# A change to a kernel

A Trainium2 kernel in raw Bass. Each change is traced through the code before it is run; then its result is given, and at the end why.

## The inputs

From the reference program:

~~~python
D_MODEL = 1024
BATCH = 1
SEQ = 512
DEPTH = 2
N_MEM = 256
N_EVEN = (DEPTH + 1) // 2
N_ODD = DEPTH // 2
ALPHA = (2.0 * DEPTH) ** 0.25
BETA = (8.0 * DEPTH) ** -0.25
LN_EPS = 1e-5
NEG = -1e30
POOL_WIDTH = D_MODEL // 2
POOL_WINDOWS = (2, 4, 8, 16)
POOL_GROUP = POOL_WIDTH // len(POOL_WINDOWS)
NSA_HEADS = 8
NSA_KV_HEADS = 2
NSA_HEAD_DIM = (D_MODEL // 2) // NSA_HEADS
NSA_GROUP = NSA_HEADS // NSA_KV_HEADS
CMP_BLOCK = 32
CMP_STRIDE = 16
SEL_BLOCK = 64
SEL_COUNT = 16
WINDOW = 512
Q_BLOCK = 128
N_BRANCH = 3
FORCE_SCORE = 1e4
ROPE_THETA = 500000.0
ROT_DIM = NSA_HEAD_DIM // 4
Q_WIDTH = NSA_HEADS * NSA_HEAD_DIM
KV_WIDTH = NSA_KV_HEADS * NSA_HEAD_DIM
GATE_WIDTH = NSA_HEADS * N_BRANCH
EVEN_SPLITS = (POOL_WIDTH, Q_WIDTH, GATE_WIDTH) + (KV_WIDTH,) * (2 * N_BRANCH)
EVEN_IN_WIDTH = sum(EVEN_SPLITS)
RNN_WIDTH = 1280
RNN_BLOCKS = 10
RNN_BLOCK_W = RNN_WIDTH // RNN_BLOCKS
CONV_WIDTH = 4
LRU_C = 8.0
X_HEADS = 4
X_HEAD_DIM = D_MODEL // X_HEADS
~~~

The reference program's inputs, by name, type and shape:

~~~text
x: float32 [1, 512, 1024]
mem: float32 [1, 256, 1024]
positions: int32 [1, 512]
e_w_in: float32 [1, 1024, 1816]
e_pool_w: float32 [1, 4, 128, 128]
e_pool_scale: float32 [1, 512]
e_cmp_pos_k: float32 [1, 32, 64]
e_cmp_pos_v: float32 [1, 32, 64]
e_cmp_wk: float32 [1, 2048, 64]
e_cmp_wv: float32 [1, 2048, 64]
e_w_out: float32 [1, 1024, 1024]
o_w_in: float32 [1, 1024, 2560]
o_conv_w: float32 [1, 4, 1280]
o_conv_b: float32 [1, 1280]
o_wa: float32 [1, 10, 128, 128]
o_ba: float32 [1, 1280]
o_wx: float32 [1, 10, 128, 128]
o_bx: float32 [1, 1280]
o_lambda: float32 [1, 1280]
o_w_out: float32 [1, 1280, 1024]
x_wq: float32 [2, 1024, 1024]
x_wkv: float32 [2, 1024, 2048]
x_wo: float32 [2, 1024, 1024]
f_w_up: float32 [2, 1024, 5632]
f_w_down: float32 [2, 2816, 1024]
ln_g: float32 [2, 3, 1024]
ln_b: float32 [2, 3, 1024]
~~~

## The kernel

This version passes the check below. Parts that the changes do not touch are left out, as marked.

~~~python
from contextlib import ExitStack
import numpy as np
import concourse.bass as bass
from concourse import mybir
F32 = mybir.dt.float32
F32R = mybir.dt.float32r
BF16 = mybir.dt.bfloat16
I32 = mybir.dt.int32
ALU = mybir.AluOpType
ACT = mybir.ActivationFunctionType
AX = mybir.AxisListType
P = 128
D = 1024
KT = D // P
SEQ = 512
TT = SEQ // P
MEM = 256
MT = MEM // P
DEPTH = 2
ALPHA = (2.0 * DEPTH) ** 0.25
EPS = 1e-5
NEG = -1e30
WINDOWS = (2, 4, 8, 16)
HEADS, KV_HEADS, HD = 8, 2, 64
GROUP = HEADS // KV_HEADS
GATES = HEADS * 3
CMP_BLOCK, CMP_STRIDE = 32, 16
NCMP = (SEQ - CMP_BLOCK) // CMP_STRIDE + 1
ROT = HD // 4
HALF = ROT // 2
RNN = 1280
RT = RNN // P
X_HEADS, X_HD = 4, D // 4
FFN = 2816
FT = FFN // P
PAD = 16
CONV = 4
COLS = 512
BANK = 512
RING = 4
C_ID = 0
C_CAUSAL = C_ID + P
C_PINV = C_CAUSAL + P
C_INVF = C_PINV + 4 * PAD
C_CMASK = C_INVF + HALF
C_ROWOK = C_CMASK + TT * 32
C_END = C_ROWOK + TT
V_POSK, V_POSV = 0, CMP_BLOCK
V_PSCALE = 2 * CMP_BLOCK
V_CONVW = V_PSCALE + 4
V_CONVB = V_CONVW + CONV * RT
V_BA = V_CONVB + RT
V_BX = V_BA + RT
V_LAM = V_BX + RT
V_END = V_LAM + RT
E_Q = 512
E_GATE = 1024
E_KV = E_GATE + GATES
E_KS = E_KV + 256
def shape_constants():
    c = np.zeros((P, C_END), np.float32)
    c[:, C_ID:C_ID + P] = np.eye(P)
    q, k = np.arange(P)[:, None], np.arange(P)[None, :]
    c[:, C_CAUSAL:C_CAUSAL + P] = np.where(k <= q, 0.0, NEG)
    for g, w in enumerate(WINDOWS):
        c[:, C_PINV + g * PAD:C_PINV + (g + 1) * PAD] = 1.0 / np.minimum(np.arange(PAD) + 1, w)
    c[:, C_INVF:C_INVF + HALF] = np.float32(500000.0) ** (-np.arange(HALF, dtype=np.float32) * np.float32(2.0) / np.float32(ROT))
    for t in range(TT):
        ends = np.arange(32) * CMP_STRIDE + CMP_BLOCK - 1
        tok = t * P + np.arange(P)
        c[:, C_CMASK + t * 32:C_CMASK + (t + 1) * 32] = np.where(ends[None, :] <= tok[:, None], 0.0, NEG)
        c[:, C_ROWOK + t] = tok >= CMP_BLOCK - 1
    return c
def plan_groups():
# ... lines 75 to 81 left out
    for l in range(DEPTH):
        if l:
            g += [("oin0", KT, 4, 0), ("oin1", KT, 4, 0), ("ra0", 0, 4, 0), ("ia0", 0, 4, 0)]
            g += [("oin2", KT, 4, 0), ("ra1", 0, 4, 0), ("ia1", 0, 4, 0)]
            g += [("oin3", KT, 4, 0), ("ra2", 0, 2, 0), ("ia2", 0, 2, 0), ("oin4", KT, 4, 0)]
            g += [("oout0", RT, 0, 4), ("oout1", RT, 0, 4)]
        g += [(f"ln{l}0_0", 0, 4, 4), (f"ln{l}0_1", 0, 4, 4)]
        g += [(f"q{l}_0", KT, 4, 0), (f"q{l}_1", KT, 4, 0), (f"xattn{l}", 0, 0, 0)]
# ... lines 90 to 100 left out
PLAN = plan_groups()
INDEX = {name: i for i, (name, _, _, _) in enumerate(PLAN)}
CHUNK0 = {name: sum(k for _, k, _, _ in PLAN[:i]) for name, i in INDEX.items()}
ACT_BEFORE = {name: sum(a for _, _, a, _ in PLAN[:i]) for name, i in INDEX.items()}
DVE_BEFORE = {name: sum(v for _, _, _, v in PLAN[:i]) for name, i in INDEX.items()}
ACT_AFTER = {name: ACT_BEFORE[name] + PLAN[i][2] for name, i in INDEX.items()}
DVE_AFTER = {name: DVE_BEFORE[name] + PLAN[i][3] for name, i in INDEX.items()}
RG_SETS = [(6, 4, "oin0", 0), (2, 4, "oin1", 0), (0, 2, "oin2", 2)]
GATE_SETS = [(8, 2, "oin2"), (4, 4, "oin3"), (0, 4, "oin4")]
Y_ORDER = [first + j for first, tiles, _ in GATE_SETS for j in range(tiles)]
OIN_COL = [2048, 1536, 1024, 512, 0]
BRANCHES = ("sel", "win", "cmp")
UNITS = [u for qb in range(TT) for u in
         [(qb, "cmp", 0, HEADS)] + [(qb, b, hh, 2) for b in ("sel", "win") for hh in range(0, HEADS, 2)]]
GATE_OF = {"cmp": 0, "sel": 1, "win": 2}
def unit_blocks(u):
    qb, b, _, heads = UNITS[u]
    return [(kb, r) for kb in range(1 if b == "cmp" else qb + 1) for r in range(heads)]
PT_BEFORE = [sum((len(unit_blocks(v)) + 3) // 4 for v in range(u)) for u in range(len(UNITS) + 1)]
def hybrid_trunk(nc, a, out):
    ctx = ExitStack()
    with ctx:
        def at(name, shape, dt, offset):
            return nc.alloc_sbuf_tensor_at(name, shape, dt, offset=offset)
        cur = [16512]
        def place(name, shape, dt):
            n = int(np.prod(shape[1:])) * mybir.dt.size(dt)
            o = cur[0]
            cur[0] += (n + 31) // 32 * 32
            return at(name, shape, dt, o), o
        x_res, _ = place("x_res", [P, TT, D], F32)
        fm_hi, _ = place("fm_hi", [P, KT, SEQ], F32R)
        fm_lo, _ = place("fm_lo", [P, KT, SEQ], F32R)
        w_raw, _ = place("w_raw", [P, RING, COLS], F32)
        w_hi, _ = place("w_hi", [P, RING, COLS], F32R)
        w_lo, _ = place("w_lo", [P, RING, COLS], F32R)
        k_mem, _ = place("k_mem", [P, KT, MEM], F32)
        v_mem, o_v = place("v_mem", [P, MT, D], F32)
# ... lines 139 to 160 left out
        G = cur[0]
# ... lines 162 to 196 left out
        R = m0
# ... lines 198 to 209 left out
        ps = ctx.enter_context(nc.psum_tensor("ps", [P, 8, BANK], F32))
        def sem(name):
            return ctx.enter_context(nc.semaphore(name))
        w_landed = [sem(f"w_landed{i}") for i in range(RING)]
        s_x = [sem(f"s_x{t}") for t in range(TT)]
        s_consts, s_mem, s_rows, s_pos = sem("s_consts"), sem("s_mem"), sem("s_rows"), sem("s_pos")
# ... lines 216 to 236 left out
        def chunk_sources():
            def rows(w, k, cols, n):
                return [(w[k * P:(k + 1) * P, cols:cols + n], 0, n)]
            for name, steps, _, _ in PLAN:
                for k in range(steps):
                    kind, n = name.split("_")[0], int(name.split("_")[1]) if "_" in name else 0
                    if name in ("ein0", "ein1"):
                        yield rows(a["e_w_in"][0], k, 512 * int(name[3]), 512)
                    elif name == "ein2":
                        yield rows(a["e_w_in"][0], k, E_KS, 512)
                    elif name == "ein3":
                        yield rows(a["e_w_in"][0], k, E_GATE, GATES + 256)
                    elif name[:4] == "eout":
                        yield rows(a["e_w_out"][0], k, 512 * int(name[4]), 512)
                    elif name[:4] == "oout":
                        yield rows(a["o_w_out"][0], Y_ORDER[k], 512 * int(name[4]), 512)
                    elif name[:3] == "oin":
                        yield rows(a["o_w_in"][0], k, OIN_COL[int(name[3])], 512)
                    elif kind[0] == "k":
                        yield rows(a["x_wkv"][int(kind[1])], k, 512 * n, 512)
                    elif kind[0] == "v":
                        yield rows(a["x_wkv"][int(kind[1])], k, D + 512 * n, 512)
                    elif kind[0] == "q":
                        yield rows(a["x_wq"][int(kind[1])], k, 512 * n, 512)
                    elif kind[:2] == "wo":
                        yield rows(a["x_wo"][int(kind[2])], k, 512 * n, 512)
                    elif kind[:2] == "dn":
                        yield rows(a["f_w_down"][int(kind[2])], k, 512 * n, 512)
                    else:
                        assert kind[:2] == "up", name
                        w = a["f_w_up"][int(kind[2])]
                        yield [(w[k * P:(k + 1) * P, 256 * n:256 * n + 256], 0, 256),
                               (w[k * P:(k + 1) * P, FFN + 256 * n:FFN + 256 * n + 256], 256, 256)]
        CHUNKS = list(chunk_sources())
        LANDS = [0] * RING
        LANDED = []
        for c, pieces in enumerate(CHUNKS):
            LANDS[c % RING] += 16 * len(pieces)
            LANDED.append(LANDS[c % RING])
        WIDTH = [sum(n for _, _, n in pieces) for pieces in CHUNKS]
        TURNED = {}
        for name, steps, na, nd in PLAN:
            if steps == 0 and "attn" not in name:
                TURNED[name] = len(TURNED) + 1
        @block.sync
        def _(sp):
# ... lines 283 to 301 left out
            def weights(first, last):
                for c in range(first, last):
                    if c >= RING:
                        sp.wait_ge(w_split, c - RING + 1)
                    for src, o, n in CHUNKS[c]:
                        sp.dma_start(w_raw[:, c % RING, o:o + n], src).then_inc(w_landed[c % RING], 16)
            def ln_params(l, i):
                sp.dma_start(ln_g[:, :], a["ln_g"][l, i].partition_broadcast(P)).then_inc(s_lnp, 16)
                sp.dma_start(ln_b[:, :], a["ln_b"][l, i].partition_broadcast(P)).then_inc(s_lnp, 16)
            weights(0, CHUNK0["ein1"])
            for half in (0, 1):
                for n, name in enumerate(("e_cmp_wk", "e_cmp_wv")):
# ... lines 314 to 316 left out
            ln_params(0, 0)
            weights(CHUNK0["ein1"], CHUNK0["k0_0"])
            sp.wait_ge(evac_d, DVE_AFTER["to"])
            sp.dma_start(mem_tok[:, :, :], a["mem"][0].rearrange("(t p) d -> p t d", p=P)).then_inc(s_mem, 16)
            weights(CHUNK0["k0_0"], CHUNK0["q0_1"])
            sp.wait_ge(x_ready, TT * 1)
            ln_params(0, 1)
            weights(CHUNK0["q0_1"], CHUNK0["up0_1"])
            sp.wait_ge(x_ready, TT * 2)
            ln_params(0, 2)
            weights(CHUNK0["up0_1"], CHUNK0["oin1"])
            sp.wait_ge(x_ready, TT * 3)
            sp.dma_start(w_gates[:, 0, :, :], a["o_wa"][0].rearrange("h i j -> i h j")).then_inc(s_wgates, 16)
            sp.dma_start(w_gates[:, 1, :, :], a["o_wx"][0].rearrange("h i j -> i h j")).then_inc(s_wgates, 16)
            sp.dma_start(posb[:, :], a["positions"][0].partition_broadcast(P)).then_inc(s_posb, 16)
            weights(CHUNK0["oin1"], CHUNK0["oout0"])
            sp.wait_ge(filled, TURNED["ia2"])
            ln_params(1, 0)
            weights(CHUNK0["oout0"], CHUNK0["q1_1"])
            sp.wait_ge(x_ready, TT * 4)
            ln_params(1, 1)
            weights(CHUNK0["q1_1"], CHUNK0["up1_1"])
            sp.wait_ge(x_ready, TT * 5)
            ln_params(1, 2)
            weights(CHUNK0["up1_1"], len(CHUNKS))
            for t in range(TT):
                sp.wait_ge(x_ready, TT * 5 + t + 1)
# ... lines 344 to 346 left out
        def _(pool):
            for c in range(len(CHUNKS)):
                s, n = c % RING, WIDTH[c]
                pool.wait_ge(w_rounded, c + 1)
                nc.gpsimd.tensor_tensor(w_lo[:, s, :n], w_raw[:, s, :n], w_hi[:, s, :n].bitcast(F32),
                                        ALU.subtract).then_inc(w_split, 1)
        def group_filled(eng, name):
            if PLAN[INDEX[name]][1]:
                eng.wait_ge(w_used, CHUNK0[name] + PLAN[INDEX[name]][1])
            else:
                eng.wait_ge(filled, TURNED[name])
        def probs_of(u, r):
            n = 32 if UNITS[u][1] == "cmp" else SEQ
            return probs[:, u % 2, r * n:(r + 1) * n]
        def bank(name, j):
            return ps[:, 4 * (INDEX[name] % 2) + j, :]
        def fm_target(tile_hi, name, j):
            t, k = 2 * int(name[-1] if name != "tm" else 0) + j // 2, 4 * (j % 2)
            return tile_hi[:, k:k + 4, t * P:(t + 1) * P]
        def quarter(p):
            return p.rearrange("p (k s) -> p k s", s=P)
        @block.tensor
        def _(pe):
            def begin(name):
                i = INDEX[name]
                if i >= 2:
                    before = PLAN[i - 2][0]
                    evacuated(before)
                return 4 * (i % 2)
            def evacuated(name):
                if ACT_AFTER[name]:
                    pe.wait_ge(evac_a, ACT_AFTER[name])
                if DVE_AFTER[name]:
                    pe.wait_ge(evac_d, DVE_AFTER[name])
            def passes(outp, k, steps, w, x, w_first):
                for n, (i, j) in enumerate(((0, 0), (0, 1), (1, 0))):
                    lhsT, rhs = (w[i], x[j]) if w_first else (x[j], w[i])
                    last = nc.tensor.matmul(outp, lhsT, rhs, start=(k == 0 and n == 0),
                                            stop=(k == steps - 1 and n == 2))
                return last
            def turn(out_, in_, n=P):
                return nc.tensor.transpose(out_, in_, ident[0:n, 0:n])
            def turn_tokens(name, tok, tiles):
                b0 = begin(name)
                for i, t in enumerate(tiles):
                    for k in range(KT):
                        last = turn(ps[:, b0 + 2 * i + k // 4, (k % 4) * P:(k % 4 + 1) * P], tok[:, t, k * P:(k + 1) * P])
                last.then_inc(filled, 1)
            fm = (fm_hi, fm_lo)
            mem = (mem_hi, mem_lo)
            def product(name, act, tokens, feature_major, col0=(0, P, 2 * P, 3 * P), ready=None, order=None):
                b0, steps = begin(name), PLAN[INDEX[name]][1]
                hi, lo = act
                for k in range(steps):
                    c = CHUNK0[name] + k
                    s, n = c % RING, WIDTH[c]
                    pe.wait_ge(w_split, c + 1)
                    if ready:
                        ready(k)
                    kk = order[k] if order else k
                    nb = len(col0) if feature_major else tokens // P
                    for j in range(nb):
                        if feature_major:
                            w = [w_[:, s, col0[j]:col0[j] + P] for w_ in (w_hi, w_lo)]
                            last = passes(ps[:, b0 + j, :tokens], k, steps, w, (hi[:, kk, :], lo[:, kk, :]), True)
                        else:
                            x = [x_[:, kk, j * P:(j + 1) * P] for x_ in (hi, lo)]
                            last = passes(ps[:, b0 + j, :n], k, steps, (w_hi[:, s, :n], w_lo[:, s, :n]), x, False)
# ... lines 415 to 473 left out
            def scores(u):
# ... lines 475 to 481 left out
                for hh in range(h0, h0 + heads):
                    half = slice((hh % 2) * HD, (hh % 2 + 1) * HD)
                    q, g, bank_ = qT[half, hh // 2, qb * P:(qb + 1) * P], hh // GROUP, b0 + hh % 2
                    if b == "cmp":
                        c0 = (hh // 2) * 32
                        last = nc.tensor.matmul(ps[:, bank_, c0:c0 + NCMP], q, kcT[half, g, :], start=False, stop=True,
                                                skip_group_check=True)
                    else:
                        n = (qb + 1) * P
                        nc.tensor.matmul(ps[:, bank_, :n], q, kT[half, BRANCHES.index(b), g, :n], start=True, stop=False,
# ... lines 492 to 495 left out
            def turn_probs(u):
                qb, b, h0, heads = UNITS[u]
                pe.wait_ge(exped, u + 1)
                blocks = unit_blocks(u)
                n = NCMP if b == "cmp" else P
                for j in range(0, len(blocks), 4):
                    i = PT_BEFORE[u] + j // 4
                    if i >= 2:
                        pe.wait_ge(pt_d, i - 1)
                    for jj, (kb, r) in enumerate(blocks[j:j + 4]):
                        p = probs_of(u, r)[:, kb * P:kb * P + n]
                        last = nc.tensor.matmul(ps[0:n, 4 + i % 2, jj * P:(jj + 1) * P], p, ident, start=True, stop=True,
                                                is_transpose=True if n == P else None)
                    last.then_inc(turned, 1)
            def weigh(u):
# ... lines 511 to 515 left out
                for r in range(heads):
                    g = (h0 + r) // GROUP
                    mine = [(i, kb) for i, (kb, rr) in enumerate(blocks) if rr == r]
                    for i, kb in mine:
                        if b == "cmp":
                            p, v = probsT[0:NCMP, u % 2, i, :], vc_tok[:, g * HD:(g + 1) * HD]
                        else:
                            c0 = 256 * BRANCHES.index(b) + P + g * HD
                            p, v = probsT[:, u % 2, i, :], kv_tok[:, kb, c0:c0 + HD]
# ... lines 525 to 534 left out
            pe.wait_ge(o_ready, len(UNITS) - TT)
            b0 = 4 * (INDEX["to"] % 2)
            for t in range(TT):
                for k in range(4):
                    last = turn(ps[:, b0 + t, k * P:(k + 1) * P], o_tok[:, t, k * P:(k + 1) * P])
            last.then_inc(filled, 1)
            product("eout0", fm, SEQ, False, ready=lambda k: evacuated(("mix", "to")[k // 4]) if k % 4 == 0 else None)
            product("eout1", fm, SEQ, False)
            pe.wait_ge(s_mem, 16)
# ... lines 544 to 549 left out
            for l in range(DEPTH):
                if l:
                    def recurrence_gates(n):
                        first, tiles, _, _ = RG_SETS[n]
                        pe.wait_ge(s_wgates, 32)
                        pe.wait_ge(conv_ready, sum(s[1] for s in RG_SETS[:n + 1]))
                        for i, kind in enumerate(("ra", "ia")):
                            b0 = begin(f"{kind}{n}")
                            for j in range(tiles):
                                last = nc.tensor.matmul(ps[:, b0 + j, :], w_gates[:, i, first + j, :], h[:, first + j, :],
                                                        start=True, stop=True)
                            last.then_inc(filled, 1)
                    product("oin0", fm, SEQ, True)
                    product("oin1", fm, SEQ, True)
                    recurrence_gates(0)
                    product("oin2", fm, SEQ, True)
                    recurrence_gates(1)
                    product("oin3", fm, SEQ, True)
                    recurrence_gates(2)
                    product("oin4", fm, SEQ, True)
                    for n in (0, 1):
                        product(f"oout{n}", (y_hi, y_lo), SEQ, False, order=Y_ORDER,
                                ready=None if n else lambda k: pe.wait_ge(y_ready, k + 1))
                def turn_normed(i):
                    for n in (0, 1):
                        pe.wait_ge(x_ready, TT * (3 * l + i) + 2 * n + 2)
                        turn_tokens(f"ln{l}{i}_{n}", x_res, (2 * n, 2 * n + 1))
                    evacuated(f"ln{l}{i}_1")
# ... lines 578 to 581 left out
                def x_scores(u):
                    v = l * TT + u
                    if u >= 2:
                        pe.wait_ge(x_exped, v - 1)
                    for r in range(X_HEADS):
                        for k in (0, 1):
                            last = nc.tensor.matmul(ps[:, 2 * (u % 2) + r // 2, (r % 2) * MEM:(r % 2 + 1) * MEM],
                                                    q_x[:, 2 * r + k, u * P:(u + 1) * P], k_mem[:, 2 * r + k, :],
                                                    start=(k == 0), stop=(k == 1))
                    last.then_inc(x_scored, 1)
# ... lines 592 to 600 left out
                    for m in range(MT):
                        for r in range(X_HEADS):
                            last = turn(ps[:, 4 + m, r * P:(r + 1) * P], px[:, u % 2, r, m * P:(m + 1) * P])
                        last.then_inc(x_turned, 1)
                pe.wait_ge(xpt_d, (l + 1) * TT)
                pe.wait_ge(xpt_a, (l + 1) * TT)
                for n in (0, 1):
                    b0 = 4 * (INDEX[f"xo{l}_{n}"] % 2)
                    for j in range(4):
                        r = 2 * n + j // 2
                        for m in range(MT):
                            c0 = r * X_HD + (j % 2) * P
                            last = nc.tensor.matmul(ps[:, b0 + j, :], v_mem[:, m, c0:c0 + P], pxT[:, m, r, :],
                                                    start=(m == 0), stop=(m == MT - 1))
                    last.then_inc(filled, 1)
                product(f"wo{l}_0", fm, SEQ, False, ready=lambda k: evacuated(f"xo{l}_{k // 4}") if k % 4 == 0 else None)
                product(f"wo{l}_1", fm, SEQ, False)
                if l == 0:
                    product("k1_0", mem, MEM, True)
                    product("k1_1", mem, MEM, True)
                turn_normed(1)
                for n in range(FT // 2):
                    product(f"up{l}_{n}", fm, SEQ, True)
                product(f"dn{l}_0", (g_hi, g_lo), SEQ, False, ready=lambda k: pe.wait_ge(g_ready, l * FT + k + 1))
                product(f"dn{l}_1", (g_hi, g_lo), SEQ, False)
                if l == 0:
                    product("v1_0", mem, MEM, False)
                    product("v1_1", mem, MEM, False)
                    turn_normed(2)
        @block.scalar
        def _(act):
            chain = [0]
            def settle(ins):
                chain[0] += 1
                ins.then_inc(a_chain, 1)
                act.wait_ge(a_chain, chain[0])
            rounded = [0]
            def round_weights(last):
                for c in range(rounded[0], min(last, len(CHUNKS))):
                    s, n = c % RING, WIDTH[c]
                    act.wait_ge(w_landed[s], LANDED[c])
                    if c >= RING:
                        act.wait_ge(w_used, c - RING + 1)
                    nc.scalar.activation(w_hi[:, s, :n], w_raw[:, s, :n], ACT.Copy).then_inc(w_rounded, 1)
                rounded[0] = max(rounded[0], last)
            def filled_by(name):
                round_weights(CHUNK0[name] + PLAN[INDEX[name]][1] + RING - 1)
                group_filled(act, name)
            def turn_evac(name, hi):
                filled_by(name)
                for j in range(4):
                    nc.scalar.activation(fm_target(hi, name, j), quarter(bank(name, j)), ACT.Copy).then_inc(evac_a, 1)
            turn_evac("x0", fm_hi)
            turn_evac("x1", fm_hi)
            filled_by("small")
            nc.scalar.activation(chan[:, :], bank("small", 0)[:, 0:V_END], ACT.Copy).then_inc(evac_a, 1)
            act.wait_ge(ang_ready, 1)
            nc.scalar.activation(trig[:, 1, :, :].rearrange("p t f -> p (t f)"), ang[:, 0, :], ACT.Sin).then_inc(trig_ready, 1)
            nc.scalar.activation(trig[:, 0, :, :].rearrange("p t f -> p (t f)"), ang[:, 1, :], ACT.Sin).then_inc(trig_ready, 1)
            act.wait_ge(sp_ready, 1)
            nc.scalar.activation(lru_c[:, 1, :], lru_c[:, 0, :], ACT.Exp).then_inc(sp_exp, 1)
            act.wait_ge(pads_ready, 1)
            filled_by("ein0")
            for j in range(4):
                nc.scalar.activation(pool_in[:, j, PAD:], bank("ein0", j), ACT.Copy).then_inc(evac_a, 1)
            filled_by("ein1")
            for j in range(4):
                nc.scalar.activation(q_tok[:, j, :], bank("ein1", j), ACT.Copy, scale=HD ** -0.5).then_inc(evac_a, 1)
            filled_by("ein2")
            for j in range(4):
                nc.scalar.activation(kv_tok[:, j, :], bank("ein2", j), ACT.Copy).then_inc(evac_a, 1)
            filled_by("ein3")
            nc.scalar.activation(gateT[:, :], bank("ein3", 0)[0:GATES, :], ACT.Sigmoid).then_inc(evac_a, 1)
            for n in (0, 1):
                nc.scalar.activation(raw_cmp[:, n, :], bank("ein3", 1 + n), ACT.Copy).then_inc(evac_a, 1)
            filled_by("mix")
            for j in range(4):
                nc.scalar.activation(fm_hi[:, j, :], bank("mix", j), ACT.Copy,
                                     scale=chan[:, V_PSCALE + j:V_PSCALE + j + 1]).then_inc(evac_a, 1)
            filled_by("tq")
            for j in range(4):
                nc.scalar.activation(qT[:, j, :], bank("tq", j), ACT.Copy).then_inc(evac_a, 1)
            filled_by("tk")
            for j in range(4):
                nc.scalar.activation(kT[:, j // 2, j % 2, :], bank("tk", j), ACT.Copy).then_inc(evac_a, 1)
            filled_by("cmp")
            b0 = 4 * (INDEX["cmp"] % 2)
            cmp_banks = ps[0:NCMP, b0:b0 + 2, :]
            nc.scalar.activation(kc_tok[:, :, :], cmp_banks[:, :, 0:HD], ACT.Copy).then_inc(evac_a, 1)
            nc.scalar.activation(vc_tok[:, :].rearrange("n (g d) -> n g d", d=HD), cmp_banks[:, :, HD:2 * HD], ACT.Copy).then_inc(evac_a, 1)
            nc.scalar.activation(gates[:, :, :].rearrange("p t c -> p (t c)"), bank("cmp", 2)[:, 0:TT * GATES], ACT.Copy).then_inc(evac_a, 1)
            filled_by("tkc")
            for g in range(KV_HEADS):
                nc.scalar.activation(kcT[:, g, :], bank("tkc", g)[:, 0:NCMP], ACT.Copy).then_inc(evac_a, 1)
            def exps(u):
                qb, b, h0, heads = UNITS[u]
                act.wait_ge(maxed, u + 1)
                for r in range(heads):
                    hh = h0 + r
                    n, c0 = (NCMP, (hh // 2) * 32) if b == "cmp" else ((qb + 1) * P, 0)
                    last = nc.scalar.activation(probs_of(u, r)[:, :n], ps[:, 2 * (u % 2) + hh % 2, c0:c0 + n], ACT.Exp,
                                                bias=negmax[:, u % 2, r:r + 1], accum_out=rowsum[:, u % 2, r:r + 1])
                last.then_inc(exped, 1)
            for u in range(len(UNITS)):
                if u >= 2:
                    act.wait_ge(summed, u - 1)
                exps(u)
            filled_by("to")
            for t in range(TT):
                nc.scalar.activation(fm_hi[:, 4:8, t * P:(t + 1) * P], quarter(bank("to", t)), ACT.Copy).then_inc(evac_a, 1)
            turn_evac("tm", mem_hi)
            def keys_evac(l):
                for n in (0, 1):
                    filled_by(f"k{l}_{n}")
                    for j in range(4):
                        nc.scalar.activation(k_mem[:, 4 * n + j, :], bank(f"k{l}_{n}", j)[:, :MEM], ACT.Copy).then_inc(evac_a, 1)
            def values_evac(l):
                for n in (0, 1):
                    filled_by(f"v{l}_{n}")
                    for m in range(MT):
                        nc.scalar.activation(v_mem[:, m, 512 * n:512 * (n + 1)], bank(f"v{l}_{n}", m), ACT.Copy).then_inc(evac_a, 1)
            def norm(l, i, spread):
                v = 3 * l + i
                last = (("eout1", "oout1")[l], f"wo{l}_1", f"dn{l}_1")[i]
                round_weights(CHUNK0[last] + PLAN[INDEX[last]][1] + RING - 1)
                if spread:
                    round_weights(rounded[0] + 5)
                act.wait_ge(ln_var, v + 1)
                nc.scalar.activation(lnc[:, 1, :], lnc[:, 0, :], ACT.Sqrt).then_inc(ln_sd, 1)
                if spread:
                    round_weights(rounded[0] + 1)
                act.wait_ge(ln_coef, v + 1)
                for t in range(TT):
                    if spread and t:
                        round_weights(rounded[0] + 1)
                    nc.scalar.activation(x_res[:, t, :], x_res[:, t, :], ACT.Identity, scale=lnc[:, 2, t:t + 1],
                                         bias=lnc[:, 3, t:t + 1]).then_inc(ln_norm, 1)
            def norm_turned(l, i):
                turn_evac(f"ln{l}{i}_0", fm_hi)
                turn_evac(f"ln{l}{i}_1", fm_hi)
            for l in range(DEPTH):
                if l:
                    gates_done = [0]
                    def gate_evac(n):
                        first, tiles, name = GATE_SETS[n]
                        if name != "oin2":
                            filled_by(name)
                        for j in range(tiles):
                            i = gates_done[0]
                            nc.scalar.activation(gg[:, :], bank(name, j), ACT.Gelu_apprx_tanh).then_inc(evac_a, 1)
                            act.wait_ge(gg_used, i + 1)
                            nc.scalar.activation(y_hi[:, first + j, :], h[:, first + j, :], ACT.Copy).then_inc(y_hi_ready, 1)
                            gates_done[0] += 1
                    def x_evac(n):
                        first, tiles, name, b = RG_SETS[n]
                        if n >= 2:
                            act.wait_ge(conv_ready, sum(s[1] for s in RG_SETS[:n - 1]))
                        act.wait_ge(pads_ready, 2)
                        filled_by(name)
                        for j in range(tiles):
                            nc.scalar.activation(x_pad[:, n % 2, j, CONV - 1:], bank(name, b + j), ACT.Copy).then_inc(evac_a, 1)
                    def lru(n):
                        first, tiles, _, _ = RG_SETS[n]
                        done = sum(s[1] for s in RG_SETS[:n])
                        if n:
                            act.wait_ge(h_ready, done)
                        filled_by(f"ra{n}")
                        for j in range(tiles):
                            nc.scalar.activation(ra[:, j, :], bank(f"ra{n}", j), ACT.Sigmoid,
                                                 bias=chan[:, V_BA + first + j:V_BA + first + j + 1]).then_inc(evac_a, 1)
                        filled_by(f"ia{n}")
                        for j in range(tiles):
                            nc.scalar.activation(ib[:, j, :], bank(f"ia{n}", j), ACT.Sigmoid,
                                                 bias=chan[:, V_BX + first + j:V_BX + first + j + 1]).then_inc(evac_a, 1)
                        act.wait_ge(evac_a, ACT_AFTER[f"ra{n}"])
                        act.wait_ge(lru_ready, 1)
                        for j in range(tiles):
                            last = nc.scalar.activation(tm[:, j, :], ra[:, j, :], ACT.Tanh, scale=lru_c[:, 0, first + j:first + j + 1])
                        settle(last)
                        for j in range(tiles):
                            nc.scalar.activation(ra[:, j, :], ra[:, j, :], ACT.Exp,
                                                 scale=lru_c[:, 1, first + j:first + j + 1]).then_inc(ta_ready, 1)
                        for j in range(tiles):
                            act.wait_ge(m2_ready, done + j + 1)
                            nc.scalar.activation(tm[:, j, :], tm[:, j, :], ACT.Sqrt).then_inc(mult_ready, 1)
                    x_evac(0)
                    x_evac(1)
                    lru(0)
                    filled_by("oin2")
                    gate_evac(0)
                    x_evac(2)
                    lru(1)
                    gate_evac(1)
                    lru(2)
                    gate_evac(2)
                norm(l, 0, l == 0)
                if l == 0:
                    keys_evac(0)
                    values_evac(0)
                norm_turned(l, 0)
                for n in (0, 1):
                    filled_by(f"q{l}_{n}")
                    for j in range(4):
                        nc.scalar.activation(q_x[:, 4 * n + j, :], bank(f"q{l}_{n}", j), ACT.Copy, scale=X_HD ** -0.5).then_inc(evac_a, 1)
                def x_exps(u):
                    v = l * TT + u
                    act.wait_ge(x_maxed, v + 1)
                    if u >= 2:
                        act.wait_ge(x_turned, MT * (v - 1))
                    for r in range(X_HEADS):
                        c0 = (r % 2) * MEM
                        last = nc.scalar.activation(px[:, u % 2, r, :], ps[:, 2 * (u % 2) + r // 2, c0:c0 + MEM], ACT.Exp,
                                                    bias=negmax[:, u % 2, r:r + 1], accum_out=rowsum[:, u % 2, r:r + 1])
                    last.then_inc(x_exped, 1)
                x_exps(0)
                for u in range(TT):
                    if u + 1 < TT:
                        x_exps(u + 1)
                    act.wait_ge(x_turned, MT * (l * TT + u) + 2)
                    nc.scalar.activation(pxT[:, 1, :, u * P:(u + 1) * P], quarter(ps[:, 5, :]), ACT.Copy).then_inc(xpt_a, 1)
                for n in (0, 1):
                    filled_by(f"xo{l}_{n}")
                    for j in range(4):
                        nc.scalar.activation(fm_hi[:, 4 * n + j, :], bank(f"xo{l}_{n}", j), ACT.Copy).then_inc(evac_a, 1)
                norm(l, 1, l == 0)
                if l == 0:
                    keys_evac(1)
                norm_turned(l, 1)
                for n in range(FT // 2):
                    name = f"up{l}_{n}"
                    filled_by(name)
                    for j in (0, 1):
                        if n:
                            act.wait_ge(evac_d, DVE_BEFORE[name] - 1 + j)
                        nc.scalar.activation(silu[:, j, :], bank(name, j), ACT.Silu).then_inc(evac_a, 1)
                    for j in (0, 1):
                        i = l * FT + 2 * n + j
                        act.wait_ge(evac_d, DVE_BEFORE[name] + j + 1)
                        nc.scalar.activation(g_hi[:, 2 * n + j, :], gf[:, j, :], ACT.Copy).then_inc(g_hi_ready, 1)
                norm(l, 2, l == 0)
# ... lines 841 to 844 left out
        def _(dve):
            chain = [0]
            def settle(ins):
                chain[0] += 1
                ins.then_inc(d_chain, 1)
                dve.wait_ge(d_chain, chain[0])
            def low_part(lo, full, hi, done):
                nc.vector.tensor_tensor(lo, full, hi.bitcast(F32), ALU.subtract).then_inc(done, 1)
            def turn_evac(name, hi, lo):
                for j in range(4):
                    dve.wait_ge(evac_a, ACT_BEFORE[name] + j + 1)
                    low_part(fm_target(lo, name, j), quarter(bank(name, j)), fm_target(hi, name, j), evac_d)
# ... lines 857 to 871 left out
            settle(nc.vector.tensor_scalar(ang[:, 1, :], ang[:, 0, :], 1.0 / (2.0 * np.pi), magic, ALU.mult, ALU.add))
            settle(nc.vector.tensor_scalar(ang[:, 1, :], ang[:, 1, :], magic, None, ALU.subtract))
            c1 = 6.28125
            c2 = float(np.float32(np.round((2 * np.pi - c1) * 2 ** 20) / 2 ** 20))
# ... lines 876 to 879 left out
            edge = 3.1415925
            settle(nc.vector.tensor_scalar(ang[:, 0, :], ang[:, 0, :], edge, -edge, ALU.min, ALU.max))
            settle(nc.vector.scalar_tensor_tensor(out=ang[:, 1, :], in0=ang[:, 0, :], scalar=-1.0, in1=ang[:, 0, :],
                                                  op0=ALU.mult, op1=ALU.max))
# ... lines 884 to 887 left out
            lam = chan[:, V_LAM:V_LAM + RT]
            settle(nc.vector.tensor_scalar(lru_c[:, 0, :], lam, -1.0, None, ALU.mult))
            nc.vector.tensor_tensor(lru_c[:, 0, :], lru_c[:, 0, :], lam, ALU.min).then_inc(sp_ready, 1)
            dve.wait_ge(sp_exp, 1)
            z, w = lru_c[:, 1, :], lru_c[:, 0, :]
            w2, acc = rot_tmp[:, 0, 0:RT], rot_tmp[:, 1, 0:RT]
            settle(nc.vector.tensor_scalar(w, z, 2.0, None, ALU.add))
            settle(nc.vector.reciprocal(w, w))
            settle(nc.vector.tensor_tensor(w, w, z, ALU.mult))
            settle(nc.vector.tensor_tensor(w2, w, w, ALU.mult))
            settle(nc.vector.tensor_scalar(acc, w2, 1.0 / 17, 1.0 / 15, ALU.mult, ALU.add))
            for n in (13, 11, 9, 7, 5, 3, 1):
                settle(nc.vector.tensor_tensor(acc, acc, w2, ALU.mult))
                settle(nc.vector.tensor_scalar(acc, acc, 1.0 / n, None, ALU.add))
            settle(nc.vector.scalar_tensor_tensor(out=acc, in0=acc, scalar=2.0, in1=w, op0=ALU.mult, op1=ALU.mult))
            settle(nc.vector.tensor_scalar(z, lam, -1.0, 0.0, ALU.mult, ALU.max))
            settle(nc.vector.tensor_tensor(acc, acc, z, ALU.add))
            nc.vector.tensor_scalar(lru_c[:, 0, :], acc, 8.0, None, ALU.mult)
            nc.vector.tensor_scalar(lru_c[:, 1, :], acc, -8.0, None, ALU.mult).then_inc(lru_ready, 1)
            dve.wait_ge(lru_ready, 1)
            for g, win in enumerate(WINDOWS):
# ... lines 909 to 920 left out
                dve.wait_ge(pooled_ready, g + 1)
            def rotate(x1, x2, cos, sin, tmp, done=None):
                t0, t1, t2 = tmp
                nc.vector.tensor_tensor(t0, x1, sin, ALU.mult)
                nc.vector.tensor_tensor(t1, x2, sin, ALU.mult)
                settle(nc.vector.tensor_tensor(t2, x1, cos, ALU.mult))
                settle(nc.vector.tensor_tensor(x2, x2, cos, ALU.mult))
                nc.vector.tensor_tensor(x1, t2, t1, ALU.subtract)
                last = nc.vector.tensor_tensor(x2, x2, t0, ALU.add)
                if done is None:
                    settle(last)
                else:
                    last.then_inc(done, 1)
            dve.wait_ge(trig_ready, 2)
            dve.wait_ge(evac_a, ACT_AFTER["ein1"])
            for t in range(TT):
                qh = q_tok[:, t, :].rearrange("p (h d) -> p h d", d=HD)
                tmp = [rot_tmp[:, i, t * 64:(t + 1) * 64].rearrange("p (h d) -> p h d", d=HALF) for i in range(3)]
                cs = [trig[:, i, t, :].unsqueeze(1).to_broadcast([P, HEADS, HALF]) for i in (0, 1)]
                rotate(qh[:, :, 0:HALF], qh[:, :, HALF:ROT], cs[0], cs[1], tmp, None if t < TT - 1 else q_ready)
            dve.wait_ge(evac_a, ACT_AFTER["ein2"])
            for b in (0, 1):
# ... lines 943 to 971 left out
            def row_max(u):
                qb, b, h0, heads = UNITS[u]
                dve.wait_ge(scored, u + 1)
                s = ps[:, 2 * (u % 2):2 * (u % 2) + 2, :]
                if b == "cmp":
                    s = s[:, :, 0:P].rearrange("p i (r n) -> p i r n", n=32)[:, :, :, 0:NCMP]
                    m = negmax[:, u % 2, :].rearrange("p (r i) -> p i r", i=2)
                else:
                    s, m = s[:, :, :(qb + 1) * P], negmax[:, u % 2, 0:2]
                nc.vector.tensor_reduce(m, s, AX.X, ALU.max, negate=True).then_inc(maxed, 1)
# ... lines 982 to 985 left out
            for u, (qb, b, h0, heads) in enumerate(UNITS):
                n = NCMP if b == "cmp" else P
                blocks = unit_blocks(u)
                for j in range(0, len(blocks), 4):
                    i, m = PT_BEFORE[u] + j // 4, min(4, len(blocks) - j)
                    dve.wait_ge(turned, i + 1)
                    nc.vector.tensor_copy(probsT[0:n, u % 2, j:j + m, :].rearrange("p b q -> p (b q)"),
# ... lines 993 to 1000 left out
                if b == "cmp":
                    settle(nc.vector.tensor_scalar(wt, wt, consts[:, C_ROWOK + qb:C_ROWOK + qb + 1], None, ALU.mult))
                dve.wait_ge(pv_done, u + 1)
                o = ps[:, 6 + u % 2, 0:heads * HD].rearrange("p (r d) -> p r d", d=HD)
                wb = wt.unsqueeze(2).to_broadcast([P, heads, HD])
                dst = o_tok[:, qb, h0 * HD:(h0 + heads) * HD]
                if b == "cmp":
                    nc.vector.tensor_tensor(dst.rearrange("p (r d) -> p r d", d=HD), o, wb, ALU.mult).then_inc(o_evac, 1)
                    dve.wait_ge(o_evac, u + 1)
                else:
                    nc.vector.tensor_tensor(o_tmp[:, :].rearrange("p (r d) -> p r d", d=HD), o, wb, ALU.mult).then_inc(o_evac, 1)
                    dve.wait_ge(o_evac, u + 1)
# ... lines 1013 to 1018 left out
            def residual(names):
                for n, name in enumerate(names):
                    group_filled(dve, name)
                    for t in range(TT):
                        xs = x_res[:, t, 512 * n:512 * (n + 1)]
                        nc.vector.scalar_tensor_tensor(out=xs, in0=xs, scalar=ALPHA, in1=bank(name, t), op0=ALU.mult,
                                                       op1=ALU.add).then_inc(evac_d, 1)
            def norm(l, i, names):
                v = 3 * l + i
                for t in range(TT):
                    for n in (0, 1):
                        dve.wait_ge(evac_d, DVE_BEFORE[names[n]] + t + 1)
                        last = nc.vector.bn_stats(stats[:, t, n, :], x_res[:, t, 512 * n:512 * (n + 1)])
                settle(last)
                for t in range(TT):
                    last = nc.vector.bn_aggr(mv[:, t, :], stats[:, t, :, :].rearrange("p a b -> p (a b)"))
                settle(last)
                nc.vector.tensor_scalar(lnc[:, 0, :], mv[:, :, 1], EPS, None, ALU.add).then_inc(ln_var, 1)
                dve.wait_ge(ln_sd, v + 1)
                settle(nc.vector.reciprocal(lnc[:, 2, :], lnc[:, 1, :]))
                nc.vector.scalar_tensor_tensor(out=lnc[:, 3, :], in0=mv[:, :, 0], scalar=-1.0, in1=lnc[:, 2, :],
                                               op0=ALU.mult, op1=ALU.mult).then_inc(ln_coef, 1)
                dve.wait_ge(s_lnp, 32 * (v + 1))
                for t in range(TT):
                    dve.wait_ge(ln_norm, TT * v + t + 1)
                    settle(nc.vector.tensor_tensor(x_res[:, t, :], x_res[:, t, :], ln_g[:, :], ALU.mult))
                    nc.vector.tensor_tensor(x_res[:, t, :], x_res[:, t, :], ln_b[:, :], ALU.add).then_inc(x_ready, 1)
                if (l, i) != (DEPTH - 1, 2):
                    turn_evac(f"ln{l}{i}_0", fm_hi, fm_lo)
                    turn_evac(f"ln{l}{i}_1", fm_hi, fm_lo)
            for l in range(DEPTH):
# ... lines 1050 to 1053 left out
                if l:
                    nc.vector.memset(x_pad[:, :, :, 0:CONV - 1].rearrange("p i j c -> p (i j) c"), 0.0).then_inc(pads_ready, 1)
                    dve.wait_ge(s_posb, 16)
                    settle(nc.vector.tensor_copy(keep[:, :], posb[:, :]))
                    settle(nc.vector.tensor_scalar(keep[:, :], keep[:, :], 0.0, None, ALU.not_equal))
                    def conv(n):
                        first, tiles, name, b = RG_SETS[n]
                        for j in range(tiles):
# ... lines 1062 to 1070 left out
                            ins.then_inc(conv_ready, 1)
                    def lru(n):
                        first, tiles, _, _ = RG_SETS[n]
                        done = sum(s[1] for s in RG_SETS[:n])
                        dve.wait_ge(evac_a, ACT_AFTER[f"ia{n}"])
                        for j in range(tiles):
                            dve.wait_ge(ta_ready, done + j + 1)
                            settle(nc.vector.tensor_tensor(ra[:, j, :], ra[:, j, :], keep[:, :], ALU.mult))
                            settle(nc.vector.tensor_tensor(gg[:, :], ra[:, j, :], ra[:, j, :], ALU.mult))
                            nc.vector.tensor_tensor(ib[:, j, :], ib[:, j, :], h[:, first + j, :], ALU.mult)
                            settle(nc.vector.scalar_tensor_tensor(out=tm[:, j, :], in0=keep[:, :], scalar=0.0, in1=tm[:, j, :],
                                                                  op0=ALU.is_equal, op1=ALU.max))
                            nc.vector.scalar_tensor_tensor(out=tm[:, j, :], in0=gg[:, :], scalar=1.0, in1=tm[:, j, :],
                                                           op0=ALU.add, op1=ALU.mult).then_inc(m2_ready, 1)
                            dve.wait_ge(m2_ready, done + j + 1)
                        for j in range(tiles):
                            dve.wait_ge(mult_ready, done + j + 1)
                            settle(nc.vector.tensor_tensor(ib[:, j, :], ib[:, j, :], tm[:, j, :], ALU.mult))
                            nc.vector.tensor_tensor_scan(h[:, first + j, :], ra[:, j, :], ib[:, j, :], 0.0,
                                                         ALU.mult, ALU.add).then_inc(h_ready, 1)
                        dve.wait_ge(h_ready, done + tiles)
                    gates_done = [0]
                    def outputs(n):
                        first, tiles, name = GATE_SETS[n]
                        for j in range(tiles):
                            i = gates_done[0]
                            dve.wait_ge(evac_a, ACT_BEFORE[name] + j + 1)
                            hj = h[:, first + j, :]
                            nc.vector.tensor_tensor(hj, hj, gg[:, :], ALU.mult).then_inc(gg_used, 1)
                            dve.wait_ge(y_hi_ready, i + 1)
                            low_part(y_lo[:, first + j, :], hj, y_hi[:, first + j, :], y_ready)
                            gates_done[0] += 1
                    conv(0)
                    conv(1)
                    lru(0)
                    outputs(0)
                    conv(2)
                    lru(1)
                    outputs(1)
                    lru(2)
                    outputs(2)
                    residual(("oout0", "oout1"))
                    norm(1, 0, ("oout0", "oout1"))
                def x_max(u):
                    dve.wait_ge(x_scored, l * TT + u + 1)
                    s = ps[:, 2 * (u % 2):2 * (u % 2) + 2, :].rearrange("p b (h m) -> p (b h) m", m=MEM)
                    nc.vector.tensor_reduce(negmax[:, u % 2, 0:X_HEADS], s, AX.X, ALU.max, negate=True).then_inc(x_maxed, 1)
# ... lines 1118 to 1138 left out
                for n in range(FT // 2):
                    name = f"up{l}_{n}"
                    group_filled(dve, name)
                    for j in (0, 1):
                        i = l * FT + 2 * n + j
# ... lines 1144 to 1154 left out
INPUTS = ["x", "mem", "positions", "e_w_in", "e_pool_w", "e_pool_scale", "e_cmp_pos_k", "e_cmp_pos_v", "e_cmp_wk",
          "e_cmp_wv", "e_w_out", "o_w_in", "o_conv_w", "o_conv_b", "o_wa", "o_ba", "o_wx", "o_bx", "o_lambda",
          "o_w_out", "x_wq", "x_wkv", "x_wo", "f_w_up", "f_w_down", "ln_g", "ln_b"]
def kernel(**inputs):
# ... lines 1159 to 1162 left out
    for name in INPUTS + ["consts"]:
        v = shape_constants() if name == "consts" else np.ascontiguousarray(inputs[name])
        arrays[f"in_{name}"] = v
        aps[name] = nc.dram_tensor(f"in_{name}", v.shape, mybir.dt.from_np(v.dtype), kind="ExternalInput").ap()
    out = nc.dram_tensor("out_x", (1, SEQ, D), F32, kind="ExternalOutput").ap()
# ... lines 1168 to 1171 left out
~~~

## The check

Each version is built for the chip and then run in the instruction-level simulator with its race detector on. The run must end, and the outputs must be finite and agree with the reference within bounds. A version can fail by a data race, a semaphore race, a deadlock, NaN or inf, wrong values, a read of memory that it has not written, or a refusal by the build. The simulator fills memory that was never written with NaN and refuses most reads of bytes that still belong to an earlier tile. The race detector takes semaphore waits and drains, with what follows from them, as order. Queue order serves between TensorE's matmuls and transposes, except in the row-tile case below; on another engine it does not order a compute instruction's write after an earlier compute instruction's read, whatever the distance. It also counts as data races, when nothing orders them, two engines on one PSUM bank and 32-partition quadrant, reads included; two matmuls from different row tiles of one tiling mode into one bank and quadrant; and two Pool instructions in which different Q7 cores both read or both write the same 16 partitions, the cores being counted from each operand's start partition. A wait on an engine's compute instruction covers its earlier compute instructions. Most reads of SBUF or PSUM bytes last written under another tensor's name are refused, padding included.

## Change 1, to the kernel above

~~~diff
--- before.py
+++ after.py
@@ -643,6 +643,9 @@
                         act.wait_ge(w_used, c - RING + 1)
                     nc.scalar.activation(w_hi[:, s, :n], w_raw[:, s, :n], ACT.Copy).then_inc(w_rounded, 1)
                 rounded[0] = max(rounded[0], last)
+            def round_on(n, name, step=None):
+                limit = CHUNK0[name] + (PLAN[INDEX[name]][1] if step is None else step) + RING - 1
+                round_weights(min(rounded[0] + n, limit))
             def filled_by(name):
                 round_weights(CHUNK0[name] + PLAN[INDEX[name]][1] + RING - 1)
                 group_filled(act, name)
@@ -741,7 +744,7 @@
             for l in range(DEPTH):
                 if l:
                     gates_done = [0]
-                    def gate_evac(n):
+                    def gate_evac(n, meanwhile):
                         first, tiles, name = GATE_SETS[n]
                         if name != "oin2":
                             filled_by(name)
@@ -751,6 +754,10 @@
                             act.wait_ge(gg_used, i + 1)
                             nc.scalar.activation(y_hi[:, first + j, :], h[:, first + j, :], ACT.Copy).then_inc(y_hi_ready, 1)
                             gates_done[0] += 1
+                            if n == 2:
+                                round_on(1, "oout0", i)
+                            elif j % 2:
+                                round_on(1, meanwhile)
                     def x_evac(n):
                         first, tiles, name, b = RG_SETS[n]
                         if n >= 2:
@@ -759,7 +766,7 @@
                         filled_by(name)
                         for j in range(tiles):
                             nc.scalar.activation(x_pad[:, n % 2, j, CONV - 1:], bank(name, b + j), ACT.Copy).then_inc(evac_a, 1)
-                    def lru(n):
+                    def lru(n, meanwhile):
                         first, tiles, _, _ = RG_SETS[n]
                         done = sum(s[1] for s in RG_SETS[:n])
                         if n:
@@ -768,31 +775,35 @@
                         for j in range(tiles):
                             nc.scalar.activation(ra[:, j, :], bank(f"ra{n}", j), ACT.Sigmoid,
                                                  bias=chan[:, V_BA + first + j:V_BA + first + j + 1]).then_inc(evac_a, 1)
-                        filled_by(f"ia{n}")
+                        round_on(1, meanwhile)
+                        group_filled(act, f"ia{n}")
                         for j in range(tiles):
                             nc.scalar.activation(ib[:, j, :], bank(f"ia{n}", j), ACT.Sigmoid,
                                                  bias=chan[:, V_BX + first + j:V_BX + first + j + 1]).then_inc(evac_a, 1)
+                        round_on(1, meanwhile)
                         act.wait_ge(evac_a, ACT_AFTER[f"ra{n}"])
                         act.wait_ge(lru_ready, 1)
                         for j in range(tiles):
                             last = nc.scalar.activation(tm[:, j, :], ra[:, j, :], ACT.Tanh, scale=lru_c[:, 0, first + j:first + j + 1])
                         settle(last)
+                        round_on(1, meanwhile)
                         for j in range(tiles):
                             nc.scalar.activation(ra[:, j, :], ra[:, j, :], ACT.Exp,
                                                  scale=lru_c[:, 1, first + j:first + j + 1]).then_inc(ta_ready, 1)
                         for j in range(tiles):
+                            round_on(1 + (j == 0), meanwhile)
                             act.wait_ge(m2_ready, done + j + 1)
                             nc.scalar.activation(tm[:, j, :], tm[:, j, :], ACT.Sqrt).then_inc(mult_ready, 1)
                     x_evac(0)
                     x_evac(1)
-                    lru(0)
+                    lru(0, "oin2")
                     filled_by("oin2")
-                    gate_evac(0)
+                    gate_evac(0, "oin3")
                     x_evac(2)
-                    lru(1)
-                    gate_evac(1)
-                    lru(2)
-                    gate_evac(2)
+                    lru(1, "oin3")
+                    gate_evac(1, "oin4")
+                    lru(2, "oin4")
+                    gate_evac(2, "oout0")
                 norm(l, 0, l == 0)
                 if l == 0:
                     keys_evac(0)
~~~

### Trace

**Step 1. The hunks in order.**
- Hunk 1 adds `round_on(n, name, step=None)` on the scalar engine. It calls `round_weights(min(rounded[0] + n, limit))` with limit = `CHUNK0[name]` + steps (or `step`) + 3. It touches `w_hi`, `w_raw`, `w_landed`, `w_used` and `w_rounded`.
- Hunk 2 gives `gate_evac` a `meanwhile` argument.
- Hunk 3 adds, after each gate tile, `round_on(1, "oout0", i)` for n == 2, and otherwise `round_on(1, meanwhile)` on odd j.
- Hunk 4 gives `lru` the argument `meanwhile`.
- Hunk 5 replaces `filled_by("ia{n}")` with `round_on(1, meanwhile)` and `group_filled`. It adds rounding after the ia evacuation, after the Tanh settle and inside the Sqrt loop, and it changes the call arguments.

**Step 2. Numbers.** Let A = `CHUNK0["oin2"]`. KT is 8 and the ra/ia groups have 0 steps, so oin2 is chunks A..A+7, oin3 is A+8..A+15, oin4 is A+16..A+23, and oout0 starts at A+24. To round chunk c, the scalar engine executes `act.wait_ge(w_used, c - RING + 1)`, so chunk c-4 must already be consumed by TensorE. `group_filled` waits for `CHUNK0 + steps`, so `w_used` counts one per chunk.

**Step 3. TensorE's bank waits.** `begin(name)` waits for the evacuation of `PLAN[i - 2]`. The plan order is oin0, oin1, ra0, ia0, oin2, ra1, ia1, oin3, ra2, ia2, oin4, oout0, oout1. The waits are therefore:
- oin2 on ra0
- ra1 on ia0
- ia1 on oin2
- oin3 on ra1
- ra2 on ia1
- ia2 on oin3
- oin4 on ra2
- oout0 on ia2

All of these evacuations are `evac_a` increments made by the scalar engine.

**Step 4. lru(0, "oin2").** `x_evac(1)` leaves `rounded` at A+3 (oin1 start + 8 + 3). `filled_by("ra0")` asks for A+3 and adds nothing. After four ra0 sigmoids, `round_on(1)` rounds chunk A+3 and needs `w_used` >= A, which is all of oin1; TensorE passed that before ra0. After ia0 it rounds A+4, which needs chunk A used. Can TensorE consume A here? `begin("oin2")` needs ra0 evacuated, and those four increments are already issued. Tanh brings A+5, j=0 brings A+6 and A+7, and j=1..3 bring A+8, A+9 and A+10, where the limit A+11 is reached. Chunk A+10 needs A+6 used, inside the oin2 product, which has no wait on later scalar work. This part closes.

**Step 5. Does removing `filled_by("ia0")` lose a wait?** Its rounding target was A+3, already met, and its `group_filled` remains. Nothing is lost.

**Step 6. gate_evac(0, "oin3").** It has two tiles. j=0 adds nothing. j=1 rounds A+11 and needs `w_used` >= A+8, which `filled_by("oin2")` had already awaited. `rounded` becomes A+12. `x_evac(2)` asks for A+11, an empty range, and `max` keeps A+12. Its two evacuations bring oin2's count to four.

**Step 7. lru(1, "oin3").** After the ra1 sigmoids, chunk A+12 needs `w_used` >= A+9, hence chunk A+8, the first of oin3. TensorE must first issue ia1 (needs oin2 evacuated: done) and then `begin("oin3")` (needs ra1 evacuated: done by the sigmoids just above). `recurrence_gates(1)` also needs `conv_ready` >= 8, and VectorE runs conv(0) and conv(1) before its lru(0). The wait can be met. `rounded` then goes to 13 (ra), 14 (ia), 15 (Tanh), 17 (j=0), 18 (j=1) and 19 (j=2), all offsets from A. The limit is A+8+8+3 = A+19, so j=3 adds none. The last chunk, A+18, needs A+14, within oin3, which runs freely once begun.

**Step 8. Landing.** `sp` loads up to `CHUNK0["oout0"]` = A+24 with only `w_split` waits, and Pool's subtract waits on `w_rounded`. Chunks A+19 and A+20 can therefore land without help from `filled`.

**Step 9. gate_evac(1, "oin4").** `GATE_SETS[1]` is `(4, 4, "oin3")`, so j runs 0..3. `filled_by("oin3")` asks for A+19, already there, and then waits `w_used` >= A+16. The limit for oin4 is A+16+8+3 = A+27.
- j=1: chunk A+19 needs `w_used` >= A+16, already met. `rounded` = A+20.
- j=3: chunk A+20 needs `w_used` >= A+17, which means chunk A+16, the first of oin4, has been used.

**Step 10. Can TensorE use chunk A+16 at that time?** After oin3, TensorE runs `recurrence_gates(2)`. ra2 needs ia1 evacuated: done in lru(1). ia2 needs all four oin3 evacuations: the Gelu at j=3 has been issued before the rounding, so that is met. Then `product("oin4", ...)` calls `begin("oin4")`, which waits `evac_a` >= `ACT_AFTER["ra2"]`. ra2's two increments come from the sigmoids in `lru(2, "oin4")`, and the scalar engine issues those only after `gate_evac(1)` returns. It is held in `gate_evac(1)` by `act.wait_ge(w_used, A+17)`.

**Step 11. Could another increment break the circle?** At the end of gate_evac(1) `evac_a` stands at `ACT_AFTER["oin3"]`, short of `ACT_AFTER["ra2"]` by 2, and scalar instructions alone raise it in this phase. `w_used` stands at A+16 and rises with TensorE's chunks only. VectorE cannot raise either count. The circle is: scalar waits for oin4's first chunk, and TensorE waits for ra2's evacuation by scalar. The Trainium skill describes the ScalarE queue as strict FIFO, so the later sigmoids cannot pass the held instruction. No timing enters into it.

**Step 12. Remaining places.** `gate_evac(2, "oout0")` rounds to at most A+24+i+3, so its last chunk needs oout0 chunk i-2. The scalar engine has produced y_hi through tile i by then, and ia2 is evacuated, so that part looks satisfiable. Each rounding keeps its `w_landed` and `w_used` waits, so no new unordered write to `w_hi` appears.

**Step 13. Weighing.** The one fault found is the circular wait at j=3 of gate_evac(1). It is met on every schedule, before any layer-1 output exists. The races examined close with the waits kept inside `round_weights`. The forecast is a hang.

Verdict before the run: it deadlocks (chance of passing: 3 in 100).

### Result

The version deadlocked.

~~~text
DeadlockException: Deadlock detected!
simulate(): machine quiescent with 18 timeline(s) still parked — deadlock:
  core 0 I-11733: parked on SemWait { wait: SyncWait { sync_type: semaphore, id: 120, ant_name: Some("w_used"), wait_mode: sem_ge_imm, wait_value: Some(309), wait_reg: None }, receive_overhead_ns: 8 }
  core 0 I-13964: parked on SemWait { wait: SyncWait { sync_type: semaphore, id: 122, ant_name: Some("evac_a"), wait_mode: sem_ge_imm, wait_value: Some(171), wait_reg: None }, receive_overhead_ns: 11 }
  core 0 I-1981: parked on SemWait { wait: SyncWait { sync_type: semaphore, id: 118, ant_name: Some("w_rounded"), wait_mode: sem_ge_imm, wait_value: Some(313), wait_reg: None }, receive_overhead_ns: 35 }
[cut]
~~~

## Trying a fix

Steps 9 to 11 found it: `w_used` 309 is A+17 (A = 292), `evac_a` 171 is TensorE's `ACT_AFTER["ra2"]`, and `w_rounded` 313 is Pool awaiting chunk A+20. The message is cut. Until `lru(2)` evacuates ra2, gate rounding must stop before A+20.

~~~diff
--- before.py
+++ after.py
@@ -758,5 +758,5 @@
                                 round_on(1, "oout0", i)
                             elif j % 2:
-                                round_on(1, meanwhile)
+                                round_on(1, meanwhile, 1)
                     def x_evac(n):
                         first, tiles, name, b = RG_SETS[n]
~~~

With step 1 the limit in `gate_evac(1)` is A+20, so j=3 adds nothing; `gate_evac(0)` still reaches A+12. Chunk A+20 moves behind the ra2 sigmoids, which open `begin("oin4")`. `lru(2)` then counts to A+26, and `filled_by("oin4")` completes A+27. The oout0 roundings need only its first three chunks, whose outputs are ready. The left-out lines and a race hidden by the hang remain the risk, a small one since every rounding keeps its waits. Chance of passing: 92 in 100.

The patched version passed the check.

The pass confirms the cure: `begin("oin4")` gets ra2's evacuations before `lru(2)` waits on oin4's chunks; the patched version was not run on a chip. One reading is false: "`evac_a` 171 is TensorE's `ACT_AFTER["ra2"]`". The scalar code counts 169 there, with left-out lines likely giving twelve; 171 is `ACT_AFTER["ia2"]`, VectorE's wait in `lru(2)`. TensorE's own wait is not among the printed lines of the message; it follows from `begin("oin4")`. Given up is the j=3 rounding in `gate_evac(1)`.

## Why change 1 failed

A wait in an in-order stream may reach only into work that needs, directly or through other engines, no later instruction of that stream. This follows from the code's wait cycle, together with the strict FIFO ScalarE queue in the Trainium skill's PSUM page. Before the change, these lines rounded only inside `filled_by(name)`, whose limit of `RING - 1` past the group needs no chunk beyond those that its `group_filled` awaits anyway. A chip would hang too (not run).

The trace in hindsight. Steps 9 to 11 decided it, and they hold. The result settles that `gate_evac(0, "oin3")` and `lru(1, "oin3")` do not block first, as steps 6 and 7 reckoned. Step 12's closure of `gate_evac(2, "oout0")` was not reached by the failing run, but the same call stands in the patched version, which passed. Step 7 relied on VectorE's `conv`, whose body is partly left out, though its `conv_ready` increment is printed.

To carry over. When work that waits on another engine is moved earlier in an in-order stream, name the exact group the wait reaches into, then check that nothing this group needs, through its `begin` or the groups before it, comes from an instruction that stands after the wait in the same stream. A limit whose last chunk waits on a chunk of the next group deserves this count at the first trip that reaches that group.
